# A change to a kernel

A Trainium2 kernel in raw Bass. Each change is traced through the code before it is run; then its result is given, and at the end why.

## The inputs

From the reference program:

~~~python
D_MODEL = 1024
BATCH = 1
SEQ = 256
DEPTH = 2
CTX_LEN = 256
GRID_W = 64
N_EVEN = (DEPTH + 1) // 2
N_ODD = DEPTH // 2
EPS = 1e-6
MLA_HEADS = 8
QK_NOPE = 64
QK_ROPE = 32
QK_HEAD = QK_NOPE + QK_ROPE
V_HEAD = 64
Q_LORA = 384
KV_LORA = 256
ROPE_BASE = 10000.0
Q_BLOCK = 128
FNET_GROUPS = 4
FNET_GROUP_W = 128
FNET_W = FNET_GROUPS * FNET_GROUP_W
CONF_GROUPS = 4
CONF_W = 512
CONF_WIDTH = 31
SC_W = 512
SC_WIDTH = 3
D_FF = -(-8 * D_MODEL // (3 * 256)) * 256
EVEN_KV_END = Q_LORA + KV_LORA + QK_ROPE
EVEN_IN = EVEN_KV_END + FNET_W
EVEN_MIX = MLA_HEADS * V_HEAD + FNET_W
ODD_IN = 2 * CONF_W + 3 * SC_W
ODD_MIX = CONF_W + SC_W
DEPTH_2 = 1
N_MIXERS = 2
N_MOD = 6
NORM_EPS = 1e-6
NA_HEADS = 16
NA_HEAD_DIM = D_MODEL // NA_HEADS
NA_WIN_H = 8
NA_WIN_W = 16
HY_FILTER_WIDTH = 64
HY_EMB_DIM = 33
HY_BANDS = (HY_EMB_DIM - 1) // 2
HY_SHORT_WIDTH = 3
HY_DECAY_TARGET = 1e-2
HY_SHORT_DECAY_PCT = 0.3
HY_LONG_DECAY_PCT = 1.5
D_FF_2 = 2816
FFN_CONV_WIDTH = 3
def setup_inputs(seed=0):
    out = dict(first_inputs(seed))
    for name, value in second_inputs(seed + 1).items():
        if name != "x":
            out[name + "_2"] = value
    return out
def setup_inputs(seed=0):
    import zlib
    import numpy as np
    out = dict(_drawn_inputs(seed))
    spreads = {}
    factors = {'ctx': 4.611,
     'a_q_ln_g': 8.0,
     'a_kv_ln_g': 8.0,
     'a_w_uq': 2.678,
     'a_w_uk': 2.957,
     'a_q_norm_g': 8.0,
     'a_k_norm_g': 8.0,
     'b_conf_dw_b': 8.0,
     'b_conf_ln_g': 7.388,
     'b_conf_ln_b': 8.0,
     'l0_norm1_2': 8.0,
     'l0_na_q_gain_2': 8.0,
     'l0_na_k_gain_2': 8.0,
     'l0_na_rpb_2': 8.0,
     'l0_ffn_conv_b_2': 31.669,
     'l0_norm2_2': 8.0}
    for name, (base, spread) in spreads.items():
        noise = np.random.default_rng([zlib.crc32(name.encode()), seed]).standard_normal(out[name].shape)
        drawn = base * np.exp(spread * noise) if base else spread * noise
        out[name] = jnp.asarray(drawn.astype(out[name].dtype))
    for name, factor in factors.items():
        out[name] = (out[name] * factor).astype(out[name].dtype)
    return out
~~~

## The kernel

This version passes the check below. Parts that the changes do not touch are left out, as marked.

~~~python
import math
from contextlib import ExitStack
import numpy as np
import concourse.bass as bass
from concourse import mybir
P = 128
D = 1024
KT = D // P
T = 256
F_FF = 2816
FT = F_FF // P
EPS = 1e-6
LAYERS = 3
MODS = 6 * KT
MLA_H, NOPE, ROPE_D, QK, VH = 8, 64, 32, 96, 64
QL_T, KVL_T, FN_T = 3, 2, 4
CONF_K, SC_K, CG = 31, 3, 4
NA_H, NA_D, GRID_W, WIN = 16, 64, 64, 16
ROWS = T // GRID_W
# ... lines 20 to 25 stand in the diff
LEAD = 4
PROBS = 3
# ... lines 28 to 35 stand in the diff
W_FF0 = W_OUT0 + KT
W_IN1, N_IN1 = W_FF0 + 3 * FT, 20
W_OUT1 = W_IN1 + N_IN1
# ... lines 39 to 53 left out
RAW_STREAM = [g for g in STREAM if g != STREAM[3]]
# ... lines 55 to 58 left out
def sums_before(g):
    return sum(n < g for n in SUM_GROUPS)
# ... lines 61 to 67 left out
def ada_issue_table():
    at = {RING + 2: 18, RING + 3: 20}
    at.update({14: 21, 17: 23, 18: 25, 19: 28, 20: 30, 21: 37, 22: 38, 23: 39, 24: 40, 25: 44})
    for w0, sums, first, cap in ((W_FF0, FF0_SUMS, 40, 92), (W_FF1, FF1_SUMS, 88, 116)):
# ... lines 72 to 87 left out
def columns(sizes):
    out, at = {}, 0
    for name, n in sizes:
        out[name] = (at, at + n)
        at += n
    return out, at
PARAMS, N_PARAMS = columns([
    ("c", LAYERS * KT * 2), ("ada_b", LAYERS * MODS), ("norm1", LAYERS * KT), ("norm2", LAYERS * KT),
    ("q_ln", QL_T), ("kv_ln", KVL_T), ("q_norm", 1), ("k_norm", 1), ("k_nope", 1),
    ("conf_dw", CG * CONF_K), ("conf_b", CG), ("ln_g", CG), ("ln_b", CG), ("sc_dw", CG * SC_K),
# ... lines 98 to 104 stand in the diff
    + [(("qk", i), 8) for i in range(UNITS)])
SQ_ORDER = (0, 1, 5, 2, 3, 4, 6, 7)
STAT_ORDER = ([("norm", 0), ("norm", 1), "kv", ("mq", 0), ("mq", 1), ("mk", 0), ("mk", 1), ("mk", 2), ("mk", 3), ("norm", 5), ("norm", 2), ("norm", 3), ("conf", 0),
               ("conf", 1),
               ("norm", 4), ("norm", 6)] + [("qk", i) for i in range(UNITS)] + [("norm", 7)])
def constant_table():
    t = np.zeros((P, N_CONSTS), np.float32)
    def put(name, a):
        c0, _ = CONSTS[name]
        t[:a.shape[0], c0:c0 + a.shape[1]] = a
# ... lines 115 to 122 left out
    inv = np.float32(10000.0) ** (-np.arange(per_axis, dtype=np.float32) / np.float32(per_axis))
# ... lines 124 to 127 left out
    cos[NOPE:QK] = np.concatenate([np.cos(ang), np.cos(ang)], axis=1).T
    sin[QK:] = np.concatenate([-np.sin(ang), np.sin(ang)], axis=1).T
    put("rope", cos + sin)
    by_tile = lambda a: a.reshape(2, P, ROPE_D).transpose(1, 0, 2).reshape(P, 2 * ROPE_D)
    put("q_cos", by_tile(np.concatenate([np.cos(ang), np.cos(ang)], axis=1)))
    put("q_sin", by_tile(np.concatenate([-np.sin(ang), np.sin(ang)], axis=1)))
    c = np.arange(P)
    w = 2 * np.pi * np.outer(c, c) / P
    put("dft_c", np.concatenate([np.cos(w), np.sin(w)], axis=1))
    w = 2 * np.pi * (np.outer(n, n) % T) / T
# ... lines 138 to 147 stand in the diff
    ALU, ACT, AX = mybir.AluOpType, mybir.ActivationFunctionType, mybir.AxisListType
    MUL, ADD, SUB = ALU.mult, ALU.add, ALU.subtract
    ctx = ExitStack()
    with ctx:
        def sb(name, shape, dt=fp):
            return ctx.enter_context(nc.sbuf_tensor(name, shape, dt))
        def sem(name):
            return ctx.enter_context(nc.semaphore(name))
# ... lines 156 to 158 left out
        a_raw = sb("a_raw", [P, AGRP, BLK])
        xT = sb("xT", [P, KT, T])
        h_hi = sb("h_hi", [P, KT, 2 * T + 2], fr)
        h_lo = sb("h_lo", [P, KT, 2 * T + 2], fr)
# ... lines 163 to 166 left out
        gain = sb("gain", [P, KT])
# ... lines 168 to 173 left out
        o_unit = ada_s[:].rearrange("p (b t) -> p b t", b=2)
# ... lines 175 to 177 left out
        tmp = big[:, 4096:6144].rearrange("p (k t) -> p k t", k=KT)
        keysT = big[:, 0:4096].rearrange("p (h t) -> p h t", h=8)
        querT = big[:, 4096:6144].rearrange("p (h t) -> p h t", h=8)
        vals = sb("vals", [P, 4, D])
        work = sb("work", [P, (PROBS + 4) * 512])
        prob = work[:, 0:PROBS * 512].rearrange("p (b t) -> p b t", b=PROBS)
        probT = work[:, PROBS * 512:].rearrange("p (b e k t) -> p b e k t", b=2, e=2, k=4)
        nmax = sb("nmax", [P, 32])
# ... lines 186 to 192 left out
        bank = [ctx.enter_context(nc.psum_tensor(f"bank{i}", [P, 2 * T], fp)) for i in range(8)]
# ... lines 194 to 196 left out
        def cc(name, lo=0, hi=None):
            c0, c1 = CONSTS[name]
            return con[:, c0 + lo:(c1 if hi is None else c0 + hi)]
        ident, ones = cc("ident"), cc("ones")
# ... lines 201 to 210 left out
        q_cos, q_sin = (cc(name).rearrange("p (t d) -> p t d", t=2) for name in ("q_cos", "q_sin"))
# ... lines 212 to 219 left out
        confp = vals[:, 0:2, :].rearrange("p a b -> p (a b)")[:, 0:CG * 288].rearrange("p (g t) -> p g t", g=CG)
        cacc = vals[:, 2, :].rearrange("p (g t) -> p g t", g=CG)
        ccen = vals[:, 3, :].rearrange("p (g t) -> p g t", g=CG)
        tap = work[:, 1536:1536 + TAP_RING * T].rearrange("p (b t) -> p b t", b=TAP_RING)
        csq = work[:, 512:1536].rearrange("p (g t) -> p g t", g=CG)
        h_whole = ([vals[:, 0:2, :].rearrange("p a b -> p (a b)")[:, 1152 + k * T:1152 + (k + 1) * T] for k in range(3)]
                   + [big[:, 3104:3104 + T]] + [tmp[:, k, :] for k in range(4, KT)])
        scp = big[:, 2048:2048 + CG * 264].rearrange("p (g t) -> p g t", g=CG)
        sacc = big[:, 4096:4096 + CG * T].rearrange("p (g t) -> p g t", g=CG)
        bias = sb("bias", [P, BIASES, GRID_W, DRS])
# ... lines 230 to 240 stand in the diff
        taps = sb("taps", [P, 2, 4])
        SCALED = T + 2
        s_hi = [h_hi[:, k, T:T + SCALED] for k in range(KT)]
        s_lo = [h_lo[:, k, T:T + SCALED] for k in range(KT)]
# ... lines 245 to 248 left out
        first_gate, first_up = (vals[:, 1, e * 512:(e + 1) * 512].rearrange("p (b t) -> p b t", b=2) for e in range(2))
        first_inv_row = vals[:, 2, 0:T]
# ... lines 251 to 254 left out
        a_loaded = [sem(f"a_loaded{i}") for i in range(AGRP)]
        fourth_loaded = [sem(f"fourth_group_loaded{i}") for i in range(AGRP)]
        hi_done, split_done, w_used = sem("w_hi_done"), sem("w_split_done"), sem("w_used")
        a_used = sem("ada_block_used")
        full = [sem(f"bank{i}_full") for i in range(8)]
# ... lines 260 to 267 left out
        ada_summed, sum_mods = sem("ada_block_summed"), sem("summed_mods_ready")
        ctx_summed = sem("ada_block_summed_for_context")
        krsq_ready, kr_taken, rope_ready = sem("rope_sq"), sem("rope_taken"), sem("rope_ready")
        tmp_ready, hhi_ready, hlo_ready = sem("norm_scaled"), sem("h_hi_ready"), sem("h_lo_ready")
# ... lines 272 to 275 left out
        f1_ready, o_hi, o_lo = sem("dft1_ready"), sem("mix_hi"), sem("mix_lo")
# ... lines 277 to 285 left out
        nmax_ready, exp_ready, rinv_ready, pT_ready, pv_done, o_copied, o_normed = (
            sem("nmax_ready"), sem("exp_ready"), sem("row_sums_inverted"), sem("probT_ready"), sem("pv_done"),
            sem("heads_copied"), sem("heads_normed"))
        sg_ready, conf_ready, cen_ready, csq_ready = (
            sem("sigmoid_ready"), sem("gated"), sem("centred"), sem("centred_sq"))
# ... lines 291 to 297 stand in the diff
        pT_other = sem("probT_ready_by_vector")
        dve_seq, act_seq = sem("dve_step"), sem("act_step")
# ... lines 300 to 305 left out
        tiles, last_taken, made_count = {}, [None] * 8, [0] * 8
# ... lines 307 to 315 left out
            place_tile(("sum", name), b, (root_ready, STAT_ORDER.index(name) + 1))
# ... lines 317 to 319 left out
                place_tile(("inv", n), 2, (inv_copied, 1))
# ... lines 321 to 323 left out
                place_tile(("inv", n), n // 2 + 1, (first_inv, n // 2))
                return
            place_stat(("norm", n), 7)
            place_tile(("inv", n), {1: 4, 6: 6}.get(n, 5), (tmp_ready, KT * (n + 1)))
# ... lines 328 to 342 left out
        place_tile(("sum", "ql"), 5, (q_biased, 1))
# ... lines 344 to 349 left out
        place_tile("rope", 2, (k_row_copied, 1))
# ... lines 351 to 371 left out
                place_tile((name, "sc", n), (7, 0, 1, 6)[n % 4], (exp_ready, at0 + n + 1))
# ... lines 373 to 391 left out
                place_tile(("inv", 5), 6, (tmp_ready, KT * 6))
# ... lines 393 to 406 left out
        for half in range(2):
            place_tile(("csum", half), 4, (cen_ready, half + 1))
            place_stat(("conf", half), 5)
            place_tile(("inv", "conf", half), 5, (cn_ready, half + 1))
# ... lines 411 to 435 left out
        def write_tile(pe, name):
            b, _, before = tiles[name]
# ... lines 438 to 452 left out
        NORMS = [("x", T, 0, 0, 0), ("c", 0, 1, 0, 0), ("x", 0, 0, 0, 1), ("x", T, 0, 1, 0),
                 ("x", 0, 0, 1, 1), ("c", T, 1, 2, 0), ("x", 0, 0, 2, 0), ("x", T, 0, 2, 1)]
        UPDATES = [0, 0, 1, 2, 3, 4, 4, 5]
# ... lines 456 to 465 left out
        def _(sp):
# ... lines 467 to 473 left out
            def ada_to(n):
                while ada_next[0] < n:
                    m = ada_next[0]
                    s, g = m % AGRP, STREAM[m // AGRP]
                    if g not in RAW_STREAM:
                        sp.dma_start(vals[:, s, :], ada[AGRP * g + s]).then_inc(fourth_loaded[s], 16)
                    else:
                        at = RAW_STREAM.index(g)
                        old = RAW_STREAM[at - 1] if at else -1
                        if old in ROW_GROUPS:
                            sp.wait_ge(a_used, AGRP * row_place(old) + s + 1)
                        elif old >= 0:
                            sp.wait_ge(ada_summed, AGRP * sums_before(old) + s + 1)
                        if g == 34:
                            sp.wait_ge(bias_used, NA_H)
                        sp.dma_start(a_raw[:, s, :], ada[AGRP * g + s]).then_inc(a_loaded[s], 16)
# ... lines 490 to 510 left out
            for pair in range(KT // 2):
                tiles_of = slice(2 * pair, 2 * pair + 2)
# ... lines 513 to 515 left out
        @block.gpsimd
        def _(pool):
            nc.gpsimd.memset(eps[:], EPS).then_inc(const_ready, 1)
# ... lines 519 to 529 stand in the diff
                    pool.wait_ge(*squared(n, k))
                    nc.gpsimd.tensor_tensor(v[:, 0, :], v[:, 0, :], v[:, k, :], ADD).then_inc(added, 1)
                    pooled[0] += 1
# ... lines 533 to 541 stand in the diff
            pool.wait_ge(lsq_ready, QL_T)
            for k in range(1, QL_T):
                if k > 1:
                    pool.wait_ge(latents_added, k - 1)
                nc.gpsimd.tensor_tensor(q_sq[:, 0:T], q_sq[:, 0:T], q_sq[:, k * T:(k + 1) * T], ADD).then_inc(latents_added, 1)
            pool.wait_ge(lsq_ready, QL_T + KVL_T)
            kv_squares = sq.rearrange("p k t -> p (k t)")
            nc.gpsimd.tensor_tensor(kv_squares[:, 0:2 * T], kv_squares[:, 0:2 * T], kv_squares[:, 2 * T:4 * T], ADD)\
# ... lines 550 to 553 left out
            for m, (g, k) in enumerate(POOL_TAPS):
# ... lines 555 to 559 left out
                first = tap[:, (m - 1) % TAP_RING, :] if k == 1 else cacc[:, g, :]
                nc.gpsimd.tensor_tensor(cacc[:, g, :], first, tap[:, m % TAP_RING, :], ADD).then_inc(pool_taps, 1)
                if k == POOL_K - 1:
                    pool.wait_ge(pool_taps, added_to(m))
                    pool.wait_ge(base_ready, POOL_CONV.index(g) + 1)
                    nc.gpsimd.tensor_tensor(cacc[:, g, :], cacc[:, g, :], ccen[:, g, :], ADD).then_inc(pool_taps, 1)
            add_squares(4)
# ... lines 567 to 589 stand in the diff
            hi_next = [0]
            steps = [0]
            def split_hi(w, s, turn):
# ... lines 593 to 595 left out
                nc.scalar.copy(w_hi[:, s, :], w_raw[:, s, :]).then_inc(hi_done, 1)
# ... lines 597 to 607 left out
            def root(name, width, bias=eps):
                b = wait_tile(act, ("sum", name))
# ... lines 610 to 613 left out
            def ada_copy(g):
# ... lines 615 to 617 left out
                nc.scalar.copy(ada_s[:], b[:, :]).then_inc(ada_copied, 1)
            def cond_copy(n, halves=range(2)):
                for half in halves:
                    b = wait_tile(act, ("cond", n, half))
                    nc.scalar.copy(cond_row[n][:, half * 512:(half + 1) * 512], b[:, :]).then_inc(cond_copied, 1)
            def square(n, k):
                src, upd = NORMS[n][0], UPDATES[n]
# ... lines 625 to 636 left out
            def shift(n, k):
                _, c0, col, layer, which = NORMS[n]
                act.wait_ge(tmp_ready, KT * n + k + 1)
                sh = mods[:, layer, 3 * KT * which + k, col:col + 1]
                nc.scalar.activation(h_hi[:, k, c0:c0 + T], tmp[:, k, :], ACT.Identity, bias=sh).then_inc(hhi_ready, 1)
# ... lines 642 to 644 left out
            def scaled_hi(layer, k):
                act.wait_ge(x_updated, 2 * layer * KT + k + 1)
                if k == 0:
                    act.wait_ge(gain_ready, layer + 1)
                    m0 = 3 * KT
                    nc.scalar.copy(h_hi[:, :, 2 * T:2 * T + 2],
                                   mods[:, layer, m0:m0 + KT, 0:1].broadcast_to([P, KT, 2])).then_inc(s_hi_ready, 1)
                nc.scalar.activation(s_hi[k][:, 0:T], xT[:, k, :], ACT.Copy, scale=gain[:, k:k + 1]).then_inc(s_hi_ready, 1)
# ... lines 653 to 672 left out
            def exponential(name, at0, query_scale, n):
                b = wait_tile(act, (name, "sc", n))
# ... lines 675 to 681 stand in the diff
                    if name == "na" and n % 4 == 3:
                        return
                    b = wait_tile(act, (name, "tr", n))
                    j, e = n // 2, n % 2
                    if j >= 2:
                        act.wait_ge(pv_done, at0 + 2 * (j - 1))
                    nc.scalar.copy(probT[:, j % 2, e, :, :], b[:, :].rearrange("p (k q) -> p k q", k=4))\
                        .then_inc(pT_ready, 1)
                def out_copied(p):
                    b = wait_tile(act, (name, "o", p))
                    if p >= 2:
                        act.wait_ge(o_lo, o0 + p - 1)
# ... lines 694 to 700 stand in the diff
                            exponential(name, at0, query_scale, n)
                        if n >= 2:
                            turned(n - 2)
                    if 1 <= j <= LEAD:
                        split_to(w_next + j - 1)
                    if j >= 4 and j % 2 == 0:
                        out_hi(j // 2 - 2)
                    if j >= 3 and j % 2:
                        out_copied(j // 2 - 1)
                for n in (2 * heads - 2, 2 * heads - 1):
                    turned(n)
                out_hi(heads // 2 - 2)
                out_copied(heads // 2 - 1)
                out_hi(heads // 2 - 1)
            def ffn(layer):
                w0, g0 = (W_FF0, W_FF1, W_FF2)[layer], FT * layer
                split_to(w0 + LEAD - 1)
                def turn(i, splits_on=True, more=True):
# ... lines 719 to 723 left out
                    def activate(s):
                        b = tiles[("up", layer, s)][0]
                        if layer < 2:
                            act.wait_ge(w_used, 6 * i + (w0 + 2 * s + 2))
                            nc.scalar.activation(act_f[:, s, :], bank[b][:, 0:T], ACT.Silu).then_inc(ff_act, 1)
                        else:
                            act.wait_ge(pads_ready, 1)
                            act.wait_ge(up_normed, 4 * i + (2 * s + 1))
                            nc.scalar.activation(gpad[:, s, 1:T + 1], gate_scaled[:, s, :], ACT.Identity,
                                                 bias=shift_cols[:, s:s + 1]).then_inc(ff_pad, 1)
# ... lines 734 to 737 left out
                    def high(s):
                        act.wait_ge(ff_mul, 2 * i + (g0 + s + 3))
                        nc.scalar.copy(g_hi[:, s, :], gate_f[:, s, :]).then_inc(ff_hi, 1)
# ... lines 741 to 760 left out
                    b = wait_tile(act, ("inv", 7))
# ... lines 762 to 774 left out
                    b = wait_tile(act, ("inv", n))
# ... lines 776 to 944 left out
            def tap_products(n):
                for m in range(made[0], made[0] + n):
                    g, k = POOL_TAPS[m]
                    src, wk = confp[:, g, 1 + k:1 + k + T], pc("conf_dw", CONF_K * g + k)
# ... lines 949 to 958 left out
            for j in range(N_IN1):
# ... lines 960 to 972 left out
                elif 8 <= j < 16 and j % 2 == 0:
# ... lines 974 to 976 left out
                    nc.scalar.copy(sgate[:, g % 2, :], b[:, 0:T]).then_inc(scc_ready, 1)
# ... lines 978 to 981 left out
                if j >= 16:
                    g = j - 16
                    act.wait_ge(sc_out, g + 1)
                    nc.scalar.copy(h_hi[:, 4 + g, 0:T], sacc[:, g, :]).then_inc(o_hi, 1)
# ... lines 986 to 990 left out
            for half in range(2):
# ... lines 992 to 995 left out
                for g in (2 * half, 2 * half + 1):
                    act.wait_ge(conf_out, g + 1)
                    nc.scalar.copy(h_hi[:, g, 0:T], cacc[:, g, :]).then_inc(o_hi, 1)
# ... lines 999 to 1010 left out
            def row_root(i):
                c0, c1 = STATS["qk", i]
                act.wait_ge(rows_summed, i + 1)
                nc.scalar.activation(stat[:, c0:c1], stat[:, c0:c1], ACT.Sqrt, bias=(eps if i < 8 else eps_h)[:],
                                     scale=1.0 / NA_D if i < 8 else 1.0).then_inc(root_ready, 1)
# ... lines 1016 to 1021 stand in the diff
            def value_copy(half, t):
                b = wait_tile(act, ("v2", half, t))
                nc.scalar.copy(vals[:, t, half * 512:(half + 1) * 512], b[:, :]).then_inc(v_ready, 1)
# ... lines 1025 to 1045 left out
        def _(dve):
            lo_next = [0]
            seq = [0]
            def step(ins):
                seq[0] += 1
                ins.then_inc(dve_seq, 1)
                dve.wait_ge(dve_seq, seq[0])
# ... lines 1053 to 1062 left out
            def ada_take(g):
                dve.wait_ge(ada_turned, row_place(g) + 1)
                at = PARAMS["ada_b"][0]
# ... lines 1066 to 1110 left out
            def norm_gain(n):
                src, c0, col, layer, which = NORMS[n]
                m0 = 3 * KT * which
# ... lines 1114 to 1129 left out
            def scaled_lo(layer, k):
                if k == 0:
                    dve.wait_ge(s_hi_ready, (KT + 1) * layer + 1)
                    m0 = 3 * KT
                    nc.vector.tensor_tensor(h_lo[:, :, 2 * T:2 * T + 2],
                                            mods[:, layer, m0:m0 + KT, 0:1].broadcast_to([P, KT, 2]),
                                            h_hi[:, :, 2 * T:2 * T + 2].bitcast(fp), SUB).then_inc(s_lo_ready, 1)
                dve.wait_ge(s_hi_ready, (KT + 1) * layer + k + 2)
                nc.vector.scalar_tensor_tensor(out=s_lo[k][:, 0:T], in0=xT[:, k, :], scalar=gain[:, k:k + 1],
                                               in1=s_hi[k][:, 0:T].bitcast(fp), op0=MUL, op1=SUB).then_inc(s_lo_ready, 1)
            def scale(n, k):
                v = ctxT if NORMS[n][0] == "c" else xT
                if n in (2, 4):
                    dve.wait_ge(first_inv, n // 2)
# ... lines 1144 to 1151 stand in the diff
                dve.wait_ge(hhi_ready, KT * n + k + 1)
                nc.vector.scalar_tensor_tensor(
                    out=h_lo[:, k, c0:c0 + T], in0=tmp[:, k, :], scalar=mods[:, layer, m0 + k, col:col + 1],
                    in1=h_hi[:, k, c0:c0 + T].bitcast(fp), op0=ADD, op1=SUB).then_inc(hlo_ready, 1)
# ... lines 1156 to 1165 left out
            def first_gain(k0):
                step(nc.vector.scalar_tensor_tensor(
                    out=gain[:, k0:k0 + 4], in0=mods[:, 0, KT + k0:KT + k0 + 4, 0], scalar=1.0,
                    in1=pc("norm1", k0, 4), op0=ADD, op1=MUL))
            def biased_maxima(n0):
                added_at = {}
# ... lines 1172 to 1193 stand in the diff
                c = STATS["mq", 0][0] + row_of(n)
                nc.vector.tensor_tensor(nmax[:, n:n + 1], nmax[:, n:n + 1], stat[:, c:c + 1], MUL)\
                    .then_inc(nmax_ready, 1)
            def attention(name, heads, at0, o0, w_next):
                def turned(n):
                    b = wait_tile(dve, (name, "tr", n))
                    j, e = n // 2, n % 2
                    if j >= 2:
                        dve.wait_ge(pv_done, at0 + 2 * (j - 1))
                    nc.vector.tensor_copy(probT[:, j % 2, e, :, :], b[:, :].rearrange("p (k q) -> p k q", k=4))\
                        .then_inc(pT_other, 1)
                def row_sums(p):
                    dve.wait_ge(exp_ready, at0 + 4 * (p + 1))
                    nc.vector.reciprocal(rinv[:, 4 * p:4 * (p + 1)], rsum[:, 4 * p:4 * (p + 1)]).then_inc(rinv_ready, 1)
                def out_normed(p):
                    b = wait_tile(dve, (name, "o", p))
                    dve.wait_ge(o_copied, at0 // 4 + p + 1)
                    nc.vector.tensor_tensor(o_unit[:, p % 2, :], o_unit[:, p % 2, :], b[:, T:2 * T], MUL).then_inc(o_normed, 1)
                def out_lo(p):
# ... lines 1213 to 1220 stand in the diff
                    if name == "na" and j >= 2 and j % 2 == 0:
                        turned(2 * j - 1)
                    if name == "na" and j + 1 < heads:
# ... lines 1224 to 1243 left out
            def project_out(layer, w0):
# ... lines 1245 to 1250 left out
                for j in range(KT):
# ... lines 1252 to 1254 left out
                    nc.vector.scalar_tensor_tensor(out=xT[:, j, :], in0=b[:, 0:T],
                                                   scalar=mods[:, layer, 2 * KT + j, 0:1], in1=xT[:, j, :],
                                                   op0=MUL, op1=ADD).then_inc(x_updated, 1)
# ... lines 1258 to 1271 left out
            def ffn(layer):
# ... lines 1273 to 1276 left out
                def turn(i, splits_on=True, more=True):
                    first, final = (isinstance(i, int) and i == n for n in (0, FT // 2 - 1))
# ... lines 1279 to 1290 left out
                    def convolve(s):
                        normed(s, 0)
                        at = PARAMS["ff_conv"][0]
# ... lines 1294 to 1476 left out
            def query_lo(k):
                src = bank[tiles["in0", k][0]][:, 0:T] if k < 2 else q_raw
# ... lines 1479 to 1489 left out
                    b = wait_tile(dve, ("sum", "ql"))
# ... lines 1491 to 1563 left out
            def key_scale(t):
# ... lines 1565 to 1574 left out
                rope = k_row[:, 4 + t * ROPE_D:4 + (t + 1) * ROPE_D].unsqueeze(1).unsqueeze(1).broadcast_to([P, 2, 4, ROPE_D])
# ... lines 1576 to 1580 left out
            b = wait_tile(dve, "rope")
# ... lines 1582 to 1608 left out
            def conv_taps(n):
                for g, k in tap_list[taps_done[0]:taps_done[0] + n]:
                    src = confp[:, g, 1 + k:1 + k + T]
# ... lines 1612 to 1628 left out
            def conv_base(g):
                acc = bank[6][:, 0:T]
                for k in range(POOL_K, CONF_K):
                    src = confp[:, g, 1 + k:1 + k + T]
# ... lines 1633 to 1646 left out
            def short_conv(g):
# ... lines 1648 to 1650 left out
                for k in range(SC_K):
                    src = scp[:, g, k:k + T]
# ... lines 1653 to 1670 left out
            def conf_normed(half):
                g = 2 * half
                inv = wait_tile(dve, ("inv", "conf", half))
# ... lines 1674 to 1766 left out
        def _(pe):
# ... lines 1768 to 1775 left out
            def ada_rows(g, ks=range(KT)):
# ... lines 1777 to 1782 left out
                for k in ks:
                    s, part = k // 2, k % 4
# ... lines 1785 to 1798 left out
                    ins = nc.tensor.matmul(b[:, 2 * m:2 * m + 2], ada_s[:, m * P:(m + 1) * P], cc("of_cond"),
                                           start=True, stop=True)
# ... lines 1801 to 1803 left out
                b = write_tile(pe, ("sum", name))
# ... lines 1805 to 1824 left out
            def norm_sums(n, part=slice(None)):
                order = sum_order(n)
                b = bank[tiles["sum", ("norm", n)][0]]
                for k in order[part]:
                    if k == order[0]:
                        write_tile(pe, ("sum", ("norm", n)))
# ... lines 1831 to 1884 left out
            def scores(name, rows, j):
                for n in (2 * j, 2 * j + 1):
# ... lines 1887 to 1893 stand in the diff
                    b = write_tile(pe, (name, "tr", n))
                    pe.wait_ge(exp_ready, at0 + n + 1)
                    for kt in range(4):
                        ins = nc.tensor.transpose(b[:, kt * P:(kt + 1) * P], prob[:, n % PROBS, kt * P:(kt + 1) * P],
                                                  ident)
                    ins.then_inc(full_of((name, "tr", n)), 1)
                def weigh(j):
                    p, t = j // 2, j % 2
                    if j == 0:
                        pe.wait_ge(v_ready, values_ready)
                    pe.wait_ge(*turned_by(name, at0, 2 * j))
                    pe.wait_ge(*turned_by(name, at0, 2 * j + 1))
# ... lines 1906 to 1913 stand in the diff
                        pe.wait_ge(rinv_ready, at0 // 4 + p + 1)
                        for n in range(4):
                            e, t = n % 2, n // 2
                            ins = nc.tensor.matmul(b[e * VH:(e + 1) * VH, T + t * P:T + (t + 1) * P],
                                                   rinv[:, 4 * p + n:4 * p + n + 1].broadcast_to([P, VH]), ident,
                                                   start=True, stop=True)
                        ins.then_inc(full_of((name, "o", p)), 1)
                for j in range(begun, 2):
                    scores(name, rows, j)
                for j in range(heads):
                    turn(2 * j)
                    turn(2 * j + 1)
                    if j + 2 < heads:
                        if name == "mla":
                            pe.wait_ge(head_ready, 2 * ((j + 2) // 2) + 2)
                        elif j == 0:
                            pe.wait_ge(head_ready, MLA_H + UNITS)
                        scores(name, rows, j + 2)
                    if j:
                        weigh(j - 1)
                weigh(heads - 1)
# ... lines 1935 to 1969 left out
            def project_out(layer, w0):
                def mixed_ready(k):
                    return (o_lo, 8 * layer + (1 + (k if layer == 2 else (k + 4) % KT)))
                if layer == 1:
                    project_two_branches(w0, mixed_ready)
                    first = 6
                else:
                    order = list(range(KT)) if layer == 2 else [4, 5, 6, 7, 0, 1, 2, 3]
                    first = 2 if layer == 2 else 4
# ... lines 1979 to 2139 left out
                    ins = nc.tensor.matmul(b[:, t * T:(t + 1) * T], fu[:, g, t * P:(t + 1) * P], cc("dft_c"),
                                           start=True, stop=True)
# ... lines 2142 to 2166 left out
            def latent_products(name, w):
                split_ready(w)
                pe.wait_ge(llo_ready, QL_T + KVL_T)
                for t in range(4):
                    b = write_tile(pe, (name, t))
                    for k in range(KVL_T):
                        at = (2 * k + t // 2, T + (t % 2) * P)
# ... lines 2174 to 2178 left out
                b = write_tile(pe, "rope")
                pe.wait_ge(krsq_ready, 1)
                for t in range(4):
                    nc.tensor.matmul(b[:, t:t + 1], kr_sq[:, t * P:(t + 1) * P], cc("of_rope", 0, 1), start=True, stop=True)
# ... lines 2183 to 2259 left out
            def qkv_block(w, ts, part, release=True, after=None):
                split_ready(w)
                for e in range(2):
# ... lines 2263 to 2266 left out
                    for n, (name, t) in enumerate(ts):
                        if k == 0:
                            write_tile(pe, name)
                        at = slice((t + 2) % 4 * P, ((t + 2) % 4 + 1) * P)
# ... lines 2271 to 2305 left out
            def head_rows(h):
                rows = slice((h % 2) * NA_D, (h % 2 + 1) * NA_D)
                return querT[rows, h // 2, :], keysT[rows, h // 2, :]
            for s in range(20, N_QKV):
                if s >= 22:
                    pe.wait_ge(head_ready, MLA_H + 10)
# ... lines 2312 to 2318 stand in the diff
    w = np.zeros((N_W, P, BLK), np.float32)
    def across(at, m, tiles=None):
        n = m.shape[1] // P
        w[at:at + n] = m.reshape(KT, P, n, P).transpose(2, 1, 0, 3).reshape(n, P, BLK)
    def ffn(at, w1, w3, w2):
        b = w[at:at + 3 * FT].reshape(FT // 2, 6, P, BLK)
# ... lines 2325 to 2329 left out
        if at == W_FF2:
            n = np.arange(3 * FT).reshape(FT // 2, 6)
            order = [n[0, :5]] + [np.r_[n[t, 0:2], n[t - 1, 5], n[t, 2:5]] for t in range(1, FT // 2)] + [n[-1, 5:]]
# ... lines 2333 to 2344 left out
        return np.stack([u.reshape(D, 4, P), v.reshape(D, 4, P)], axis=2).reshape(D, 8 * P)
    across(W_IN1, np.concatenate([woven(gate, a), woven(scc, sx), sb_], axis=1))
# ... lines 2347 to 2364 left out
def pack_params(i):
    t = np.zeros((P, N_PARAMS), np.float32)
    def put(name, a):
        c0, c1 = PARAMS[name]
        assert a.shape[1] == c1 - c0, name
        t[:a.shape[0], c0:c1] = a
# ... lines 2371 to 2384 left out
    put("k_nope", np.tile(i["a_k_norm_g"][0][:NOPE], 2)[:, None])
# ... lines 2386 to 2390 left out
    put("na_q", np.tile(i["l0_na_q_gain_2"], 2)[:, None])
    put("na_k", np.tile(i["l0_na_k_gain_2"], 2)[:, None])
# ... lines 2393 to 2399 left out
    side = (TOEP - rpb.shape[2]) // 2
# ... lines 2401 to 2417 left out
~~~

## The check

Each version is built for the chip and then run in the instruction-level simulator with its race detector on. The run must end, and the outputs must be finite and agree with the reference within bounds. A version can fail by a data race, a semaphore race, a deadlock, NaN or inf, wrong values, a read of memory that it has not written, or a refusal by the build. The simulator fills memory that was never written with NaN and refuses most reads of bytes that still belong to an earlier tile. The race detector takes semaphore waits and drains, with what follows from them, as order. Queue order serves between TensorE's matmuls and transposes, except in the row-tile case below; on another engine it does not order a compute instruction's write after an earlier compute instruction's read, whatever the distance. It also counts as data races, when nothing orders them, two engines on one PSUM bank and 32-partition quadrant, reads included; two matmuls from different row tiles of one tiling mode into one bank and quadrant; and two Pool instructions in which different Q7 cores both read or both write the same 16 partitions, the cores being counted from each operand's start partition. A wait on an engine's compute instruction covers its earlier compute instructions. Most reads of SBUF or PSUM bytes last written under another tensor's name are refused, padding included.

## Change 1, to the kernel above

~~~diff
--- before.py
+++ after.py
@@ -20,6 +20,8 @@
 TOEP = 2 * GRID_W - 1
 DRS = 2 * ROWS - 1
 MASKED = -1e30
+NEAR = GRID_W // 2 + WIN // 2
+RAW_COLS = NEAR + WIN // 2
 BLK = KT * P
 RING = 6
 AGRP = 4
@@ -28,8 +30,9 @@
 POOL_CONV = (0, 2)
 TAP_RING = 8
 BIASES = 4
-IN_ADA = 9
-BIAS_HOMES = BIASES + IN_ADA
+RAW_EARLY, RAW_LATE = 2, 6
+HOMES_EARLY, HOMES_LATE = 3, 6
+BIAS_HOMES = HOMES_EARLY + HOMES_LATE
 W_IN0, N_IN0 = 0, 10
 W_UQ, N_UQ = 10, 3
 W_UK, W_UV, W_OUT0 = 13, 14, 15
@@ -98,7 +101,7 @@
     ("na_q", 1), ("na_k", 1), ("q_gain", 1), ("k_gain", 1), ("ff_conv", FT * 4)])
 N_SELECT = 142
 CONSTS, N_CONSTS = columns([
-    ("ident", P), ("ones", 1), ("of_pair", 2), ("of_rope", MLA_H), ("of_query", 1), ("of_cond", 2), ("rope", T), ("dft_c", 2 * P), ("dft_n", 2 * 2 * T), ("mask", GRID_W), ("q_cos", 2 * ROPE_D), ("q_sin", 2 * ROPE_D)])
+    ("ident", P), ("ones", 1), ("of_pair", 2), ("of_rope", MLA_H), ("of_query", 1), ("of_cond", 2), ("rope", T), ("dft_c", 2 * P), ("dft_n", 2 * 2 * T), ("mask", 2 * NEAR), ("q_cos", 2 * ROPE_D), ("q_sin", 2 * ROPE_D)])
 STATS, N_STAT = columns(
     [(("norm", n), 2) for n in range(8)] + [("kv", 4), ("ql", 2)]
     + [(("mq", t), MLA_H) for t in range(2)] + [(("mk", t), MLA_H) for t in range(4)] + [ (("conf", 0), CG), (("conf", 1), CG)]
@@ -138,10 +141,13 @@
     norm = 1.0 / math.sqrt(T * P)
     both = np.stack([np.cos(w) * norm, -np.sin(w) * norm])
     put("dft_n", both.reshape(2, 2, P, T).transpose(2, 0, 1, 3).reshape(P, 4 * T))
-    q = np.arange(P) % GRID_W
-    k = np.arange(GRID_W)
-    first = np.clip(q - WIN // 2, 0, GRID_W - WIN)[:, None]
-    put("mask", np.where((k >= first) & (k < first + WIN), 0.0, MASKED))
+    masks = []
+    for half in range(2):
+        q = np.arange(P) // ROWS + GRID_W // 2 * half
+        k = np.arange(NEAR) + (GRID_W - NEAR) * half
+        first = np.clip(q - WIN // 2, 0, GRID_W - WIN)[:, None]
+        masks.append(np.where((k >= first) & (k < first + WIN), 0.0, MASKED))
+    put("mask", np.concatenate(masks, axis=1))
     return t
 def program(nc, weights, ada, xt_in, ctx1_in, ctx2_in, params_in, consts_in, rpb_in, out_t):
     fp, fr = mybir.dt.float32, mybir.dt.float32r
@@ -230,11 +236,27 @@
         cond_row = [bias[:].rearrange("p b c d -> p (b c d)")[:, 0:D], cc("dft_n")]
         ctx_row, pair_out = work[:, 1024:2048], work[:, 2048:3072]
         cond_row.append(ctx_row)
-        in_ada = a_raw[:].rearrange("p s b -> p (s b)")[:, 0:IN_ADA * GRID_W * DRS]\
-            .rearrange("p (h c d) -> p h c d", h=IN_ADA, c=GRID_W)
-        def bias_of(h):
-            s = h % BIAS_HOMES
-            return bias[:, s] if s < BIASES else in_ada[:, s - BIASES]
+        flat_bias, flat_ada = bias[:].rearrange("p b c d -> p (b c d)"), a_raw[:].rearrange("p s b -> p (s b)")
+        def raw_slot(h):
+            return h % RAW_EARLY if h < HOMES_EARLY else RAW_EARLY + (h - HOMES_EARLY) % RAW_LATE
+        def raw_loads(h):
+            return sum(raw_slot(g) == raw_slot(h) for g in range(h + 1))
+        def raw_of(h):
+            n = raw_slot(h)
+            v, at = (flat_bias, n) if n < RAW_EARLY else (flat_ada, n - RAW_EARLY)
+            return v[:, at * RAW_COLS * DRS:(at + 1) * RAW_COLS * DRS]
+        def bias_of(h, t):
+            n = h % BIAS_HOMES
+            v, at = ((flat_bias, RAW_EARLY * RAW_COLS * DRS + n * 2 * NEAR * ROWS) if n < HOMES_EARLY else
+                     (flat_ada, RAW_LATE * RAW_COLS * DRS + (n - HOMES_EARLY) * 2 * NEAR * ROWS))
+            return v[:, at + t * NEAR * ROWS:at + (t + 1) * NEAR * ROWS]
+        def key_span(name, n):
+            if name == "mla":
+                return slice(0, 2 * T)
+            return slice(0, 3 * P + (NEAR - GRID_W // 2) * ROWS) if n // 2 % 2 == 0 else \
+                slice(P - (NEAR - GRID_W // 2) * ROWS, 4 * P)
+        by_rows = lambda a: a.rearrange("p (r c) -> p r c", r=ROWS)
+        by_cols = lambda a: a.rearrange("p (c r) -> p r c", r=ROWS)
         nsq = work[:, 0:1024].rearrange("p (b t) -> p b t", b=2)
         rows_of = work[:, 1024:3072].rearrange("p (b t) -> p b t", b=4)
         gpad = vals[:, 0, 0:2 * (T + 2)].rearrange("p (b t) -> p b t", b=2)
@@ -291,7 +313,7 @@
         whole_ready = sem("h_whole_ready")
         conv_done, base_ready = sem("conv_group_done"), sem("conv_base_ready")
         cn_ready, conf_out, scc_ready, sc_out = sem("conf_normed"), sem("conf_silu"), sem("scc_ready"), sem("short_out")
-        b_loaded = [sem(f"bias_loaded{i}") for i in range(BIAS_HOMES)]
+        b_loaded = [sem(f"bias_loaded{i}") for i in range(RAW_EARLY + RAW_LATE)]
         bias_ready, bias_used = sem("bias_masked"), sem("bias_used")
         ff_act, ff_mul, ff_hi, ff_lo = sem("ff_activated"), sem("ff_product"), sem("ff_hi"), sem("ff_lo")
         ff_pad, ff_cv = sem("ff_padded"), sem("ff_convolved")
@@ -519,11 +541,12 @@
             nc.gpsimd.memset(eps_q[:], QK * EPS).then_inc(const_ready, 1)
             nc.gpsimd.memset(eps_h[:], NA_D * EPS).then_inc(const_ready, 1)
             def load_bias(h):
-                if h >= BIAS_HOMES:
-                    pool.wait_ge(bias_used, h - (BIAS_HOMES - 1))
-                src = bass.AP(rpb_in.tensor, h * TOEP * DRS + (GRID_W - 1) * DRS,
-                              [[1, 2], [-DRS, GRID_W], [1, GRID_W * DRS]])
-                pool.dma_start(bias_of(h).rearrange("p c d -> p (c d)"), src).then_inc(b_loaded[h % BIAS_HOMES], 16)
+                if raw_loads(h) > 1:
+                    before = max(g for g in range(h) if raw_slot(g) == raw_slot(h))
+                    pool.wait_ge(bias_ready, 2 * (before + 1))
+                src = bass.AP(rpb_in.tensor, h * TOEP * DRS + (GRID_W - 1 - WIN // 2) * DRS,
+                              [[-DRS, GRID_W // 2], [1, ROWS], [1, RAW_COLS * DRS]])
+                pool.dma_start(raw_of(h), src).then_inc(b_loaded[raw_slot(h)], 16)
             def add_squares(n):
                 v = sq_of(n)
                 for k in range(1, POOLED[n]):
@@ -533,9 +556,16 @@
                     if k + 1 < POOLED[n]:
                         pool.wait_ge(added, pooled[0])
             def mask_bias(h):
-                pool.wait_ge(b_loaded[h % BIAS_HOMES], 16 * (h // BIAS_HOMES + 1))
-                nc.gpsimd.tensor_tensor(bias_of(h), bias_of(h), cc("mask").unsqueeze(2).broadcast_to([P, GRID_W, DRS]),
-                                        ADD).then_inc(bias_ready, 1)
+                pool.wait_ge(b_loaded[raw_slot(h)], 16 * raw_loads(h))
+                if h >= BIAS_HOMES:
+                    pool.wait_ge(bias_used, h - (BIAS_HOMES - 1))
+                for t in range(2):
+                    c0 = WIN // 2 * (1 - t)
+                    nc.gpsimd.tensor_tensor(
+                        bias_of(h, t).rearrange("p (c r) -> p c r", r=ROWS),
+                        raw_of(h).rearrange("p (c d) -> p c d", d=DRS)[:, c0:c0 + NEAR, 0:ROWS][:, :, ::-1],
+                        cc("mask", t * NEAR, (t + 1) * NEAR).unsqueeze(2).broadcast_to([P, NEAR, ROWS]), ADD)\
+                        .then_inc(bias_ready, 1)
             pooled = [0]
             add_squares(0)
             add_squares(1)
@@ -567,23 +597,23 @@
             add_squares(6)
             pool.wait_ge(s_tab, 16)
             pool.wait_ge(ada_summed, AGRP * sums_before(24))
-            for h in range(BIASES):
+            for h in range(RAW_EARLY):
                 load_bias(h)
-            for h in range(BIASES):
+            mask_bias(0)
+            load_bias(2)
+            mask_bias(1)
+            mask_bias(2)
+            pool.wait_ge(ada_summed, AGRP * sums_before(34))
+            for h in range(HOMES_EARLY, HOMES_EARLY + RAW_LATE):
+                load_bias(h)
+            for h in range(HOMES_EARLY, NA_H):
                 mask_bias(h)
-            pool.wait_ge(ada_summed, AGRP * sums_before(34))
-            for h in range(BIASES, BIAS_HOMES):
-                load_bias(h)
-            for h in range(BIASES, BIAS_HOMES):
-                mask_bias(h)
-            for h in range(BIAS_HOMES, NA_H):
-                load_bias(h)
-            for h in range(BIAS_HOMES, NA_H):
-                mask_bias(h)
+                if h + RAW_LATE < NA_H:
+                    load_bias(h + RAW_LATE)
             for p in range(NA_H // 2 - 1):
                 pool.wait_ge(o_hi, 16 + p + 1)
-                nc.gpsimd.tensor_tensor(h_lo[:, p, 0:T], o_unit[:, p % 2, :], h_hi[:, p, 0:T].bitcast(fp), SUB)\
-                    .then_inc(o_lo, 1)
+                nc.gpsimd.tensor_tensor(by_rows(h_lo[:, p, 0:T]), by_cols(o_unit[:, p % 2, :]),
+                                        by_rows(h_hi[:, p, 0:T].bitcast(fp)), SUB).then_inc(o_lo, 1)
             add_squares(7)
         @block.scalar
         def _(act):
@@ -675,7 +705,8 @@
                 act.wait_ge(nmax_ready, at0 + n + 1)
                 if n >= PROBS:
                     act.wait_ge(full_of((name, "tr", n - PROBS)), tiles[name, "tr", n - PROBS][1][1])
-                nc.scalar.activation(prob[:, n % PROBS, :], b[:, :], ACT.Exp, bias=nmax[:, n:n + 1],
+                at = key_span(name, n)
+                nc.scalar.activation(prob[:, n % PROBS, at], b[:, at], ACT.Exp, bias=nmax[:, n:n + 1],
                                      scale=query_scale(n), accum_out=rsum[:, n:n + 1]).then_inc(exp_ready, 1)
             def attention(name, heads, at0, o0, query_scale, w_next, begun=0):
                 def turned(n):
@@ -694,7 +725,10 @@
                     nc.scalar.copy(o_unit[:, p % 2, :], b[:, 0:T]).then_inc(o_copied, 1)
                 def out_hi(p):
                     act.wait_ge(o_normed, at0 // 4 + p + 1)
-                    nc.scalar.copy(h_hi[:, p, 0:T], o_unit[:, p % 2, :]).then_inc(o_hi, 1)
+                    if name == "na":
+                        nc.scalar.copy(by_rows(h_hi[:, p, 0:T]), by_cols(o_unit[:, p % 2, :])).then_inc(o_hi, 1)
+                    else:
+                        nc.scalar.copy(h_hi[:, p, 0:T], o_unit[:, p % 2, :]).then_inc(o_hi, 1)
                 for j in range(heads):
                     for n in (2 * j, 2 * j + 1):
                         if n >= begun:
@@ -1016,6 +1050,8 @@
             def head_copy(i):
                 b = wait_tile(act, ("qt", i))
                 half, t = (i // 4, i % 4) if i < 8 else ((i - 8) // 2, i % 2)
+                if i < 8:
+                    t = (1, 2, 0, 3)[t]
                 dst = (keysT if i < 8 else querT)[:, 4 * half:4 * half + 4, t * P:(t + 1) * P]
                 nc.scalar.activation(dst, b[:, :].rearrange("p (f t) -> p f t", f=4), ACT.Copy,
                                      scale=pc("na_k" if i < 8 else "na_q")).then_inc(head_ready, 1)
@@ -1144,8 +1180,12 @@
                     inv = first_inv_row
                 else:
                     inv = wait_tile(dve, ("inv", n))[:, 0:T]
-                nc.vector.scalar_tensor_tensor(out=tmp[:, k, :], in0=v[:, k, :], scalar=gain[:, k:k + 1],
-                                               in1=inv, op0=MUL, op1=MUL).then_inc(tmp_ready, 1)
+                if n == 6:
+                    out, v, inv = by_cols(tmp[:, k, :]), by_rows(v[:, k, :]), by_rows(inv)
+                else:
+                    out, v = tmp[:, k, :], v[:, k, :]
+                nc.vector.scalar_tensor_tensor(out=out, in0=v, scalar=gain[:, k:k + 1], in1=inv, op0=MUL, op1=MUL)\
+                    .then_inc(tmp_ready, 1)
             def shift_low(n, k):
                 src, c0, col, layer, which = NORMS[n]
                 m0 = 3 * KT * which
@@ -1172,22 +1212,20 @@
                 for n in (n0, n0 + 1):
                     b = wait_tile(dve, ("na", "sc", n))
                     h, t = 2 * (n // 4) + n % 2, n // 2 % 2
-                    if t == 0:
-                        dve.wait_ge(bias_ready, h + 1)
-                    m0 = 3 + 2 * t
-                    nc.vector.tensor_tensor(
-                        b[:, T:2 * T].rearrange("p (r c) -> p r c", r=ROWS),
-                        b[:, T:2 * T].rearrange("p (r c) -> p r c", r=ROWS),
-                        bias_of(h)[:, :, m0 - ROWS + 1:m0 + 1][:, :, ::-1].rearrange("p c r -> p r c"), ADD)\
-                        .then_inc(dve_seq, 1)
-                    seq[0] += 1
+                    dve.wait_ge(bias_ready, 2 * h + t + 1)
+                    at = key_span("na", n)
+                    near = bias_of(h, t)
+                    first = P - at.start
+                    for local, part in ((b[:, at.start:P], near[:, 0:first]), (b[:, 3 * P:at.stop], near[:, first:])):
+                        nc.vector.tensor_tensor(local, local, part, ADD).then_inc(dve_seq, 1)
+                        seq[0] += 1
                     added_at[n] = seq[0]
                 for n in (n0, n0 + 1):
                     dve.wait_ge(dve_seq, added_at[n])
                     if n // 2 % 2 == 1:
                         dve.sem_inc(bias_used, 1)
-                    nc.vector.tensor_reduce(nmax[:, n:n + 1], bank[tiles["na", "sc", n][0]][:, :], AX.X, ALU.max, negate=True)\
-                        .then_inc(nmax_ready, 1)
+                    nc.vector.tensor_reduce(nmax[:, n:n + 1], bank[tiles["na", "sc", n][0]][:, key_span("na", n)], AX.X,
+                                            ALU.max, negate=True).then_inc(nmax_ready, 1)
             def maximum(name, n):
                 b = wait_tile(dve, (name, "sc", n))
                 step(nc.vector.tensor_reduce(nmax[:, n:n + 1], b[:, :], AX.X, ALU.max, negate=True))
@@ -1213,8 +1251,12 @@
                     dve.wait_ge(o_hi, o0 + p + 1)
                     if name == "na":
                         dve.wait_ge(o_lo, o0 + p)
-                    nc.vector.tensor_tensor(h_lo[:, p, 0:T], o_unit[:, p % 2, :], h_hi[:, p, 0:T].bitcast(fp), SUB)\
-                        .then_inc(o_lo, 1)
+                    if name == "na":
+                        nc.vector.tensor_tensor(by_rows(h_lo[:, p, 0:T]), by_cols(o_unit[:, p % 2, :]),
+                                                by_rows(h_hi[:, p, 0:T].bitcast(fp)), SUB).then_inc(o_lo, 1)
+                    else:
+                        nc.vector.tensor_tensor(h_lo[:, p, 0:T], o_unit[:, p % 2, :], h_hi[:, p, 0:T].bitcast(fp), SUB)\
+                            .then_inc(o_lo, 1)
                 if name == "na":
                     biased_maxima(0)
                 for j in range(heads):
@@ -1887,7 +1929,8 @@
                     b = write_tile(pe, (name, "sc", n))
                     q, k = rows(2 * (j // 2) + n % 2)
                     t = j % 2
-                    nc.tensor.matmul(b[:, :], q[:, t * P:(t + 1) * P], k, start=True, stop=True)\
+                    at = key_span(name, n)
+                    nc.tensor.matmul(b[:, at], q[:, t * P:(t + 1) * P], k[:, at], start=True, stop=True)\
                         .then_inc(full_of((name, "sc", n)), 1)
             def attention(name, heads, at0, rows, values, values_ready, begun):
                 def turn(n):
@@ -1906,8 +1949,11 @@
                     b = write_tile(pe, (name, "o", p)) if t == 0 else bank[tiles[(name, "o", p)][0]]
                     for kt in range(4):
                         for e in range(2):
-                            ins = nc.tensor.matmul(b[e * VH:(e + 1) * VH, t * P:(t + 1) * P], values(2 * p + e, kt),
-                                                   probT[:, j % 2, e, kt, :], start=(kt == 0), stop=(kt == 3))
+                            at = key_span(name, 2 * j)
+                            keys = slice(max(at.start - kt * P, 0), min(at.stop - kt * P, P))
+                            ins = nc.tensor.matmul(b[e * VH:(e + 1) * VH, t * P:(t + 1) * P],
+                                                   values(2 * p + e, kt)[keys], probT[keys, j % 2, e, kt, :],
+                                                   start=(kt == 0), stop=(kt == 3))
                             if kt == 3:
                                 ins.then_inc(pv_done, 1)
                     if t == 1:
@@ -2312,7 +2358,7 @@
                     scores("na", head_rows, s - 22)
                 qkv_block(W_QKV + s, [(("v2", 1, t), t) for t in range(4)], s - 20)
                 turn_rows(s)
-            attention("na", NA_H, 16, head_rows, lambda h, kt: vals[:, kt, h * NA_D:(h + 1) * NA_D], 12, 2)
+            attention("na", NA_H, 16, head_rows, lambda h, kt: vals[:, (2, 0, 1, 3)[kt], h * NA_D:(h + 1) * NA_D], 12, 2)
             project_out(2, W_OUT2)
             ffn(2)
 def pack_weights(i):
~~~

### Trace

1. The diff, in order.
- Constants: `NEAR`=40, `RAW_COLS`=48, `RAW_EARLY`=2, `RAW_LATE`=6, `HOMES_EARLY`=3, `HOMES_LATE`=6, `BIAS_HOMES`=9 (was 13).
- `mask` in `CONSTS` grows from 64 to 80 columns, one 40-wide mask per query half.
- New `raw_slot`, `raw_loads`, `raw_of`, `bias_of(h, t)`, `key_span`, `by_rows`, `by_cols` over `bias` and `a_raw`.
- `b_loaded` has 8 semaphores. `load_bias` and `mask_bias` are rewritten, with two `bias_ready` increments per head.
- Pool: new load/mask order and permuted `h_lo` writes.
- ACT: exponentials over a span, permuted `h_hi`, key tiles placed (1, 2, 0, 3).
- DVE: `scale` for n=6 writes columns first; `biased_maxima` does two adds per tile; `out_lo` is permuted.
- PE: score matmuls over a span, value matmuls over partition subsets, value tiles (2, 0, 1, 3).

2. Do the buffers fit? One raw load is 48*7=336 floats, one home 2*40*4=320. In `bias`: 2*336+3*320=1632 of 4*64*7=1792. In `a_raw`: 6*336+6*320=3936 of 4096. Raws and homes are disjoint. `consts` grows 64 bytes per partition; the SBUF total cannot be formed here.

3. Is the DMA source right? The partition is 4*q'+r, at (63-8)*7-7q'+r, so raw column j, entry d holds table column 55-q'+j, entry r+d. Half 0 needs 63+kc-q', so j=kc+8, and `c0`=8 gives 8..47. Half 1 has q=q'+32 and kc=24+i, so j=i, `c0`=0. Entries 0..3 reversed give 3+r-kr, the old index. The highest read is 55*7+3+335=723, below 889; at q'=31 the base is 168. In bounds.

4. Do 40 columns hold every window? Query column 31 sees 23..38, inside 0..39. Column 32 sees 24..39 and column 63 sees 48..63, inside 24..63. The dropped keys had -1e30 before, so maxima and sums keep their values.

5. Token order. Only `n == 6` is permuted: `by_cols(tmp)` receives `by_rows` of `xT` and of `inv`, so position 4c+r gets raster 64r+c. The context columns are untouched. Key tiles 0,1 (context) go to 1,2 and tiles 2,3 (local) to 0,3. Values (2, 0, 1, 3) pair identically. Span 0:416 is columns 0..31, context, columns 32..39; span 96:512 is columns 24..31, context, 32..63. The bias pieces are 128+32 and 32+128 of 160. `by_rows(h_hi) = by_cols(o_unit)` restores raster order, and both `h_lo` writers do likewise.

6. Bias semaphores. Slots: h=0,1,2 use 0,1,0; h=3..8 use 2..7; h=9 uses 2; h=15 uses 2 for the third load, threshold 48. `load_bias(2)` waits `bias_ready` 2, both adds of head 0. `load_bias(9)` follows mask 3 and waits 8. `mask_bias(9)` waits `b_loaded` 32 and `bias_used` 1, so home 0 is free. Head 15 waits 7, releasing home 6. DVE waits 2h+t+1: head 0 gives 1, 2; head 15 gives 31, 32. `bias_used` rises once per head, after that tile's second add. Reloading `a_raw` for group 34 waits 16, which implies every mask and load is done.

7. Can Pool's longer stay in masking deadlock? Its `o_lo` work begins after mask 15, which needs `bias_used` 7. Heads 6 and 7 finish in `biased_maxima(14)`, on DVE trip j=6. The first ACT wait on the new `o_lo` is `out_copied(2)` at j=7, after exponentials 14 and 15. `sc` 14 needs exponential 10, from ACT trip 5. DVE can therefore reach 7 first, and no cycle forms. Head 3 now depends on `sums_before(34)`, formerly head 4. The scheduling lines of those sums are partly left out.

8. Does the span leave stale reads? Exponential n=2 (t=1) leaves prob columns 0:96 unwritten, and n=0 leaves 416:512, while transposes read all 128-column pieces. Those bytes belong to `work`, and MLA attention wrote all three slots in full. Later users are other views of `work`, the same tensor. The exponential formerly overwrote all of it under the same waits, so earlier writers stay ordered through `exp_ready`. `exponential(n+3)` waits for transpose n. After the transpose these keys occupy partitions that `keys` excludes. The maximum and accumulator use only the written span.

9. DVE adds: each reads one PSUM operand and one SBUF slice and writes in place, the two pieces being disjoint. `seq` rises twice, and the reduction waits for `added_at[n]`. The reads and writes stay within one score bank already waited for.

10. Value matmuls. For t=0, kt=3 uses rows 0:32; for t=1, kt=0 uses rows 96:128. Both operands start at the same legal partition. `start` at kt=0 clears the bits of its bank and quadrants, but the t=0 group is complete by then, so its data stays.

11. Could rows 0:32 and 96:128 count as conflicting row tiles in one bank? Both write the same `o` bank and quadrants in 32-row mode, in `weigh(J)` and `weigh(J+1)`. No semaphore orders the pair directly: the probT waits cover only `weigh(J-1)`. Between them the queue holds kt-independent work: the 128-row transposes of turns 2J+4 and 2J+5, which occupy every row, then the score matmuls. Those are of another mode, where queue order serves on each side, so the pair is ordered through them. Within one group the short matmul neighbours only 128-row ones, also another mode. The Trainium skill states that matmuls start and complete in program order, yet warns about row tiles sharing a bank, so this stays the one doubt.

12. Score matmuls keep their row tile per bank: banks (7, 0, 1, 6)[n%4] have fixed parity of n, hence a fixed half of 64 rows. A width of 416 stays inside one bank.

13. Forecast: indices, values, counts and buffers agree. The riskiest new access is the rows-96:128 matmul into the `o` bank after the rows-0:32 one, closed by the intervening `nc.tensor.transpose(b[:, kt * P:(kt + 1) * P], ...)`. A data race there is the leading alternative; a pass is expected.

Verdict before the run: it passes the check (chance of passing: 73 in 100).

### Result

The version was refused by the build.

~~~text
ValueError: I-1176: neuron-cc cannot compile the DMA traced at kernel.py:549. Its source access pattern on rpb is [[-7, 32], [1, 4], [1, 336]] ([step, count] in elements, after Bass reshaped it to match the other side), starting at element 385. Dim 0 has a step of -7, and only a later dim may step backwards through DRAM. Issue one DMA for each step of dim 0, or copy in forward order and reorder afterwards (a matmul with a flipped identity reverses the partitions of finite values).
  line 2462, in kernel: got = run(nc, [arrays], core_ids=[0]).results[0]["out_t"]
~~~

## Trying a fix

The build refuses the bias load because dim 0 of its `rpb` source is [-7, 32], starting at 385 = 55*7. The changed `load_bias` puts the query column outermost with `-DRS`; the old source began with [1, 2] and stepped backwards only in dim 1. Step 3 checked addresses, not this direction. Partition 4q'+r makes the query column the outer loop, so ascending columns always give -7. A repair has to make the table ascend with the partition. Laying tokens out by descending column does so while `key_span` stays valid: half 0 holds queries 63..32 and keys 63..24, half 1 queries 31..0 and keys 39..0. The table column is 63+8t-n+u', so the load starts at 24. The mask, `by_cols` and Pool's raw read must reverse too. One DMA per query column would multiply the loads.

~~~diff
--- before.py
+++ after.py
@@ -144,6 +144,6 @@
     masks = []
     for half in range(2):
-        q = np.arange(P) // ROWS + GRID_W // 2 * half
-        k = np.arange(NEAR) + (GRID_W - NEAR) * half
+        q = GRID_W - 1 - (np.arange(P) // ROWS + GRID_W // 2 * half)
+        k = GRID_W - 1 - (np.arange(NEAR) + (GRID_W - NEAR) * half)
         first = np.clip(q - WIN // 2, 0, GRID_W - WIN)[:, None]
         masks.append(np.where((k >= first) & (k < first + WIN), 0.0, MASKED))
@@ -257,5 +257,5 @@
                 slice(P - (NEAR - GRID_W // 2) * ROWS, 4 * P)
         by_rows = lambda a: a.rearrange("p (r c) -> p r c", r=ROWS)
-        by_cols = lambda a: a.rearrange("p (c r) -> p r c", r=ROWS)
+        by_cols = lambda a: a.rearrange("p (c r) -> p r c", r=ROWS)[:, :, ::-1]
         nsq = work[:, 0:1024].rearrange("p (b t) -> p b t", b=2)
         rows_of = work[:, 1024:3072].rearrange("p (b t) -> p b t", b=4)
@@ -545,6 +545,6 @@
                     before = max(g for g in range(h) if raw_slot(g) == raw_slot(h))
                     pool.wait_ge(bias_ready, 2 * (before + 1))
-                src = bass.AP(rpb_in.tensor, h * TOEP * DRS + (GRID_W - 1 - WIN // 2) * DRS,
-                              [[-DRS, GRID_W // 2], [1, ROWS], [1, RAW_COLS * DRS]])
+                src = bass.AP(rpb_in.tensor, h * TOEP * DRS + (GRID_W - NEAR) * DRS,
+                              [[DRS, GRID_W // 2], [1, ROWS], [1, RAW_COLS * DRS]])
                 pool.dma_start(raw_of(h), src).then_inc(b_loaded[raw_slot(h)], 16)
             def add_squares(n):
@@ -561,8 +561,8 @@
                     pool.wait_ge(bias_used, h - (BIAS_HOMES - 1))
                 for t in range(2):
-                    c0 = WIN // 2 * (1 - t)
+                    c0 = WIN // 2 * t
                     nc.gpsimd.tensor_tensor(
                         bias_of(h, t).rearrange("p (c r) -> p c r", r=ROWS),
-                        raw_of(h).rearrange("p (c d) -> p c d", d=DRS)[:, c0:c0 + NEAR, 0:ROWS][:, :, ::-1],
+                        raw_of(h).rearrange("p (c d) -> p c d", d=DRS)[:, c0:c0 + NEAR, 0:ROWS][:, ::-1, ::-1],
                         cc("mask", t * NEAR, (t + 1) * NEAR).unsqueeze(2).broadcast_to([P, NEAR, ROWS]), ADD)\
                         .then_inc(bias_ready, 1)
~~~

Every source step is now positive, and the highest read is 168+31*7+3+335=723, still below 889. Raw columns 0..39 and 8..47, reversed, give the needed entries; `by_cols` reverses both the layer-2 token write and the return to raster order. Buffers, spans and semaphore counts stay unchanged. New risks are the backward-stepping write of `tmp` on DVE and the doubly reversed Pool read; the row tiles of step 11 remain untested, since the build stopped earlier. A pass is more likely than not. Chance of passing: 70 in 100.

The patched version failed with a data race.

~~~text
PsumBankConflict: PSUM bank conflict (core 0): PE WRITE(bank4) and the earlier PE WRITE(bank4) both use PSUM bank 4, partitions 0-31, and nothing orders them: the earlier instruction is PE instruction #5148 and engine PE is only synchronized with PE instructions through #5139. PSUM collision: two Tensor Engine matmuls from different row tiles (stationary operands at SBUF partitions 0 and 96, tiling mode 32x64) write the same PSUM bank quadrant (partitions 0-63 and 0-63) without ordering. The PE array runs different row tiles of one tiling mode concurrently; on trn2 this is NRT error 1004 (PSUM_COLLISION) at 4 or more fp32 columns per matmul and silently wrong sums at 1-2 columns. Order the two with a semaphore wait, or put them on different banks. (neuron-cc's scheduler fences such pairs, in a pass concourse does not run; Tile serializes the accesses to each PSUM bank.)
[cut]
~~~

### A second try, on top of the first

The first fault is gone: the build accepts the ascending load, and the run reaches a race it had hidden, the pair doubted in step 11. For t=0, `key_span` ends at 416, so kt=3 multiplies rows 0:32; for t=1 it starts at 96, so kt=0 uses rows 96:128. Per head, both write the same 64 partitions of one `o` bank, in mode 32x64. The message counts PE as synchronized only through #5139, short of #5148: intervening transposes and score matmuls do not order these row tiles. The change's `keys` slice set this off. A repair has to make the later write wait for the earlier. `pv_done` already rises on both kt=3 matmuls, reaching at0+2j after `weigh(j - 1)`; waiting there keeps the shortened contraction and needs no other bank.

~~~diff
--- before.py
+++ after.py
@@ -1948,4 +1948,6 @@
                     pe.wait_ge(*turned_by(name, at0, 2 * j + 1))
                     b = write_tile(pe, (name, "o", p)) if t == 0 else bank[tiles[(name, "o", p)][0]]
+                    if name == "na" and t == 1:
+                        pe.wait_ge(pv_done, at0 + 2 * j)
                     for kt in range(4):
                         for e in range(2):
~~~

Both kt=3 matmuls of `weigh(j - 1)` are issued before this wait and raise `pv_done` to exactly at0+2j, so it cannot deadlock; later increments follow the wait on PE. The opposite succession, rows 96 then rows 0, likely lies behind the reuse of the `o` bank through `write_tile`. Remaining risks are wrong values from the reversed token order and a later race in layer 2, which this stop may have hidden. Chance of passing: 76 in 100.

The patched version passed the check.

The pass confirms the mirrored load and the wait together; the patched version was not run on a chip. It cures both faults. Neither repair was the only one, although the tries say "has to": the build message also offers one DMA for each step of dim 0 or a forward copy reordered afterwards, and the race message also offers different banks. "intervening transposes and score matmuls do not order these row tiles" fits the message, which names bank 4: `weigh(14)` and `weigh(15)`, the pair with no such instructions between, write bank 5.

## Why change 1 failed

The build message gives the first rule: only a later dim of a DRAM source may step backwards. Before the change the leading `[1, 2]` kept `-DRS` in dim 1.

The second rule is in the Trainium skill's PSUM page: different row tiles may not access one bank at the same time, and software must order them. Before the change each value matmul contracted all 128 rows, so no two row tiles met in an `o` bank.

On a chip. The build refuses this version, so no program exists and nothing reaches a chip.

The trace in hindsight. Step 3 stopped short: its addresses are in bounds, but it assumed that in-range addresses make a legal DMA pattern. The printed diff showed `-DRS` moving from second place, behind `[1, 2]`, to dim 0.

Step 11 named the right pair and then dismissed it. Its claim that transposes always lie between `weigh(J)` and `weigh(J+1)` is false at the end of the loop: trip j = 15 runs `weigh(14)`, then `weigh(heads - 1)` at once. There rows 0:32 (kt = 3) are followed by rows 96:128 (kt = 0), in one `o` bank and the same quadrants, while the probT waits cover weighs only up to 13. Step 13 rests its closing on those transposes. Step 10's "the t=0 group is complete by then" assumes the same order and falls with it. The first try's run met a race of this kind in bank 4, so at an earlier pair of weighs, with such transposes between. The patched version lacks it at every such pair: `pe.wait_ge(pv_done, at0 + 2 * j)` requires the preceding t = 0 weigh complete, `weigh(14)` included.

To carry over. When a change rebuilds a hand-written DRAM access pattern for a DMA, check the sign of each step by its dim position as well as the address range; a backward step that built in a later dim can be refused in dim 0. Order two matmuls from different row tiles of one tiling mode that write one PSUM bank and quadrant with a semaphore wait, or put them on different banks; where an order is said to rest on instructions in between, trace the loop's final trip and the call after it too.
